# A change to a kernel

A Trainium2 kernel in Tile for eight cores. Each change is traced through the code before it is run; then its result is given, and at the end why.

## The inputs

From the reference program:

~~~python
D_MODEL = 1024
BATCH = 1
SEQ = 1024
DEPTH = 2
N_A_LAYERS = DEPTH // 2
N_B_LAYERS = DEPTH - N_A_LAYERS
CHUNK = 128
A_WIDTH = 2 * D_MODEL
A_GROUPS = 8
A_GROUP_CH = A_WIDTH // A_GROUPS
HEAD_DIM = 64
N_Q_HEADS = D_MODEL // HEAD_DIM
N_KV_HEADS = 4
Q_PER_KV = N_Q_HEADS // N_KV_HEADS
B_WIDTH = N_Q_HEADS * HEAD_DIM
KV_WIDTH = N_KV_HEADS * HEAD_DIM
WINDOW = 128
BLOCK = 128
EPS = 1e-6
kernel_name = "yoco_gmlp_swa_sink_hybrid"
_drawn_inputs = setup_float32
def setup_float32(seed: int = 0) -> dict:
    key = jax.random.key(0)
    ks = jax.random.split(key, 20)
    f32 = jnp.float32
    nrm = lambda k, shape, scale: jax.random.normal(k, shape, f32) * scale
    x = jax.random.normal(ks[0], (BATCH, SEQ, D_MODEL), f32)
    a_w_in = nrm(ks[1], (N_A_LAYERS, D_MODEL, 3 * A_WIDTH), D_MODEL ** -0.5)
    a_ln_g = 1.0 + nrm(ks[2], (N_A_LAYERS, A_WIDTH), 0.05)
    a_ln_b = nrm(ks[3], (N_A_LAYERS, A_WIDTH), 0.02)
    a_w_s = nrm(ks[4], (N_A_LAYERS, A_GROUPS, CHUNK, CHUNK), CHUNK ** -0.5)
    a_b_s = 1.0 + nrm(ks[5], (N_A_LAYERS, A_GROUPS, CHUNK), 0.1)
    a_w_out = nrm(ks[6], (N_A_LAYERS, A_WIDTH, D_MODEL), A_WIDTH ** -0.5)
    a_pre_g = 1.0 + nrm(ks[7], (N_A_LAYERS, D_MODEL), 0.05)
    a_post_g = 1.0 + nrm(ks[8], (N_A_LAYERS, D_MODEL), 0.05)
    kv_norm_g = 1.0 + nrm(ks[9], (D_MODEL,), 0.05)
    w_k = nrm(ks[10], (D_MODEL, KV_WIDTH), D_MODEL ** -0.5)
    w_v = nrm(ks[11], (D_MODEL, KV_WIDTH), D_MODEL ** -0.5)
    b_w_in = nrm(ks[12], (N_B_LAYERS, D_MODEL, 2 * B_WIDTH), D_MODEL ** -0.5)
    b_sinks = nrm(ks[13], (N_B_LAYERS, N_Q_HEADS), 0.5)
    b_w_out = nrm(ks[14], (N_B_LAYERS, B_WIDTH, D_MODEL), B_WIDTH ** -0.5)
    b_pre_g = 1.0 + nrm(ks[15], (N_B_LAYERS, D_MODEL), 0.05)
    b_post_g = 1.0 + nrm(ks[16], (N_B_LAYERS, D_MODEL), 0.05)
    return {"x": x, "a_w_in": a_w_in, "a_ln_g": a_ln_g, "a_ln_b": a_ln_b, "a_w_s": a_w_s,
            "a_b_s": a_b_s, "a_w_out": a_w_out, "a_pre_g": a_pre_g, "a_post_g": a_post_g,
            "kv_norm_g": kv_norm_g, "w_k": w_k, "w_v": w_v, "b_w_in": b_w_in, "b_sinks": b_sinks,
            "b_w_out": b_w_out, "b_pre_g": b_pre_g, "b_post_g": b_post_g}
def setup_float32(seed=0):
    import zlib
    import numpy as np
    out = dict(_drawn_inputs(seed))
    spreads = {}
    factors = {'a_ln_b': 5.672}
    for name, (base, spread) in spreads.items():
        noise = np.random.default_rng([zlib.crc32(name.encode()), seed]).standard_normal(out[name].shape)
        drawn = base * np.exp(spread * noise) if base else spread * noise
        out[name] = __import__('jax').numpy.asarray(drawn.astype(out[name].dtype))
    for name, factor in factors.items():
        out[name] = (out[name] * factor).astype(out[name].dtype)
    return out
def setup_inputs():
    return {k: jnp.asarray(v).astype(jnp.bfloat16) for k, v in setup_float32(0).items()}
~~~

## The kernel

This version passes the check below. Parts that the changes do not touch are left out, as marked.

~~~python
from contextlib import ExitStack
import numpy as np
import ml_dtypes
import concourse.bass as bass
from concourse import mybir
from concourse.libnrt import (
    PhysicalAddress,
    get_dma_mask_from_physical,
    logical_to_physical_core_id,
)
AF = mybir.ActivationFunctionType
ALU = mybir.AluOpType
AX = mybir.AxisListType
BF = mybir.dt.bfloat16
F32 = mybir.dt.float32
I16 = mybir.dt.int16
PE = mybir.EngineType.PE
POOL = mybir.EngineType.Pool
DVE = mybir.EngineType.DVE
ACT = mybir.EngineType.Activation
P = 128
D = 1024
KT = 8
EPS = 1e-6
DEPTH = 4
NH = 16
SLOPES = [2.0 ** (-8.0 * (h + 1) / NH) for h in range(NH)]
BIG = 1.0e30
def input_shard_spec():
    return {}
def _consts():
    t = np.arange(P)[:, None]
    c = np.arange(P)[None, :]
    ident = (t == c).astype(np.float32)
    triu = (t <= c).astype(np.float32)
    prevm = (c > t).astype(np.float32)
    base = np.concatenate([ident, triu, prevm], axis=1)
    near = np.where(c <= t, t - c, P + t - c).astype(np.float32)
    first = np.where(c <= t, t - c, BIG).astype(np.float32)
# ... lines 40 to 47 left out
def kernel(tc, ins, outs):
# ... lines 49 to 60 left out
    with (
        tc.sbuf_pool(name="w", bufs=1) as wp,
        tc.sbuf_pool(name="s", bufs=1) as sp,
        tc.sbuf_pool(name="r", bufs=2) as rp,
        tc.psum_pool(name="pa", bufs=2) as pa,
        ExitStack() as es,
    ):
        pb_cm = tc.psum_pool(name="pb", bufs=4)
        pb = pb_cm.__enter__()
        st_peer = sp.tile([P, 4], F32, name="st_peer")
        y_recv = sp.tile([P, D], BF, name="y_recv")
        kv_prev = sp.tile([P, 768], BF, name="kv_prev")
        gath = [sp.tile([P, D], BF, name=f"gath{i}") for i in range(1, 8)]
# ... lines 74 to 77 left out
        ) as cc:
            def send(slot, make, recv=None, acquire=()):
                for arm in tc.SwitchCoreId([POOL], n=256):
                    lg = arm.logical
# ... lines 82 to 121 left out
            def n_eng(a, b):
                return 16 if (a // 4) == (b // 4) else 8
            x_all = x_d[0]
            def rows_of(idx):
                return x_all[bass.ds(idx * P, P), :]
            x_own = sp.tile([P, D], BF, name="x_own")
            x_peer = sp.tile([P, D], BF, name="x_peer")
            base = sp.tile([P, 3 * P], BF, name="base")
            nc.scalar.dma_start(out=base[:], in_=base_d[:, :])
            gr = sp.tile([32, P], BF, name="gr")
# ... lines 132 to 135 left out
            def ld(out, in_):
                inst = nc.sync.dma_start(out=out, in_=in_)
                ins_ = inst.ins
                if len(big) >= DEPTH:
                    tc.add_manual_dep(
# ... lines 141 to 146 left out
                    )
                big.append(ins_)
            wv = wp.tile([P, KT, D], BF, tag="w0", name="wv")
            wu = wp.tile([P, KT, D], BF, tag="w1", name="wu")
            wz = wp.tile([P, KT, D], BF, tag="w2", name="wz")
            w_in_k = w_in_d[0].rearrange("(k p) n -> p k n", p=P)
            def ld_v(k):
                nc.sync.dma_start(
                    out=wv[:, k, :],
                    in_=w_in_k[:, k, bass.ds(half * D + 2 * D, D)],
                )
# ... lines 158 to 172 left out
            ws = sp.tile([P, 4, P], BF, name="ws")
            brow = sp.tile([2, D], BF, name="brow")
            trow = sp.tile([2, 512], BF, name="trow")
            nc.gpsimd.memset(brow[:], 1.0)
            rows = sp.tile([P, 4], F32, name="rows")
# ... lines 178 to 189 left out
            def ld_u(f):
                ld(
                    wu[:, :, bass.ts(f, 256)],
                    w_in_k[:, :, bass.ds(half * D + f * 256, 256)],
                )
            def ld_z(f):
                ld(
                    wz[:, :, bass.ts(f, 256)],
                    w_in_k[:, :, bass.ds(half * D + 4 * D + f * 256, 256)],
                )
# ... lines 200 to 202 left out
            wo = wp.tile([P, KT, D], BF, name="wo")
# ... lines 204 to 206 left out
            gpa = sp.tile([P, D], BF, name="gpa")
            gpb = sp.tile([P, D], BF, name="gpb")
            ld(gpa[:], ins["a_post_g"][0].partition_broadcast(P))
            ld(gpb[:], ins["b_post_g"][0].partition_broadcast(P))
            wkv = wp.tile([P, KT, 512], BF, name="wkv")
# ... lines 212 to 217 left out
            dist = sp.tile([P, P], BF, name="dist")
            sink = sp.tile([P, NH], BF, name="sink")
# ... lines 220 to 224 left out
            wq = wp.tile([P, KT, D], BF, tag="w0", name="wq")
            wzb = wp.tile([P, KT, D], BF, tag="w1", name="wzb")
# ... lines 227 to 235 left out
            wob = wp.tile([P, KT, D], BF, tag="w2", name="wob")
            wob_k = ins["b_w_out"][0].rearrange("(k p) n -> p k n", p=P)
            def ld_wob(after):
                for k in range(KT):
                    first = nc.sync.dma_start(out=wob[:, k, :], in_=wob_k[:, k, :])
                    if k == 0:
                        tc.add_manual_dep(
                            first.ins,
                            after.name,
                            mybir.DependencyInfo(
                                mybir.DependencyClass.Sync, mybir.DependencyReason.DATA
                            ),
                            reason="leave the queues to the exchange",
                        )
            ident = base[:, 0:P]
            triu = base[:, P : 2 * P]
            prevm = base[:, 2 * P : 3 * P]
            neghalf = sp.tile([P, 2], F32, name="neghalf")
            nc.gpsimd.memset(neghalf[:], -0.5)
            ones_f = sp.tile([P, P], F32, name="ones_f")
            nc.gpsimd.memset(ones_f[:], 1.0)
            ones_b = sp.tile([P, 1], BF, name="ones_b")
# ... lines 258 to 260 left out
            ident_f = sp.tile([P, P], F32, name="ident_f")
            tiny = sp.tile([P, 4], F32, name="tiny")
            warm = sp.tile([P, 512], BF, name="warm")
# ... lines 264 to 266 left out
            def keep_warm(ps, n, cols=512):
                for _ in range(n):
                    nc.tensor.matmul(
                        ps,
                        warm[:, 0:P],
                        warm[:, 0:cols],
                        start=True,
                        stop=True,
                        skip_group_check=True,
                    )
            wm = pb.tile([P, 512], F32, tag="b", name="wm")
            keep_warm(wm[:], 7)
            gains = sp.tile([P, 32], F32, name="gains")
            gps = pb.tile([P, 32], BF, tag="b", name="gps")
# ... lines 281 to 283 left out
            ssx = sp.tile([P, 2], F32, name="ssx")
            rstd_x = sp.tile([P, 2], F32, name="rstd_x")
            msx = sp.tile([P, 2], F32, name="msx")
            xTg = sp.tile([P, KT, 2, P], BF, tag="xs", name="xTg")
            v_sb = [sp.tile([P, D], BF, name=f"v_sb{i}") for i in range(2)]
            vps = [
                [pa.tile([P, 512], F32, tag="ac"[i], name=f"vps{i}{c}") for c in range(2)]
                for i in range(2)
            ]
            def x_prep(i, xt):
                sq = rp.tile([P, D], BF, tag="sq", name="sq")
                nc.scalar.activation(sq[:], xt[:], AF.Square, accum_out=ssx[:, i : i + 1])
                for q in range(2):
                    xps = pb.tile([P, 4, P], BF, tag="b", name="xps")
                    for k in range(4):
                        nc.tensor.transpose(xps[:, k, :], xt[:, bass.ts(q * 4 + k, P)], ident)
                    nc.vector.tensor_tensor(
                        xTg[:, q * 4 : q * 4 + 4, i, :],
                        xps[:],
                        gains[:, q * 4 : q * 4 + 4].unsqueeze(2).to_broadcast([P, 4, P]),
                        ALU.mult,
                    )
            def v_mm(k, i, c):
                nc.tensor.matmul(
                    vps[i][c][:],
                    xTg[:, k, i, :],
                    wv[:, k, bass.ts(c, 512)],
                    start=(k == 0),
                    stop=(k == KT - 1),
                )
            def v_k(k, i):
                for c in range(2):
                    v_mm(k, i, c)
# ... lines 317 to 321 left out
            ssxe = sp.tile([P, 1], F32, name="ssxe")
# ... lines 323 to 330 left out
            rbc = pb.tile([P, 2, P], F32, tag="b", name="rbc")
            for i in range(2):
                dg = rp.tile([P, P], F32, tag="dg", name="dg")
                nc.vector.tensor_scalar_mul(dg[:], ident_f[:], rstd_x[:, i : i + 1])
                nc.tensor.matmul(rbc[:, i, :], ones_f[:], dg[:], start=True, stop=True)
            hT = sp.tile([P, KT, 2, P], BF, tag="hh", name="hT")
            for q in range(4):
                nc.vector.tensor_tensor(
                    hT[:, q * 2 : q * 2 + 2, :, :].rearrange("p k i t -> p k (i t)"),
                    xTg[:, q * 2 : q * 2 + 2, :, :].rearrange("p k i t -> p k (i t)"),
                    rbc[:].rearrange("p i t -> p (i t)").unsqueeze(1).to_broadcast([P, 2, 256]),
                    ALU.mult,
                )
            v_k(4, 0)
            v_k(4, 1)
            gps2 = pb.tile([P, 32], BF, tag="b", name="gps2")
            nc.tensor.transpose(gps2[:, 0:32], gr[0:32, :], ident[0:32, 0:32])
            nc.vector.tensor_copy(gains[:, 8:32], gps2[:, 8:32])
            ghalf = sp.tile([P, 8], F32, name="ghalf")
# ... lines 350 to 352 left out
            wcT = sp.tile([P, 4, P], BF, name="wcT")
            wps = pb.tile([P, 4, P], BF, tag="b", name="wps")
            for g in range(4):
                nc.tensor.transpose(wps[:, g, :], ws[:, g, :], ident)
            nc.vector.tensor_tensor(
                wcT[:], wps[:], triu.unsqueeze(1).to_broadcast([P, 4, P]), ALU.mult
            )
            stats = sp.tile([P, 2, 2, 6], F32, name="stats")
            st_own = sp.tile([P, 4], F32, name="st_own")
            st_send = sp.tile([P, 4], F32, name="st_send")
# ... lines 363 to 387 left out
            def uz_mm(w, f2, name):
                ps = pb.tile([P, 2, 256], F32, tag="b", name=name)
# ... lines 390 to 400 left out
            def u_part(f2):
                ups = uz_mm(wu, f2, "ups")
                u_sb = rp.tile([P, 2, 256], BF, tag="u_sb", bufs=4, name="u_sb")
                nc.scalar.activation(u_sb[:], ups[:], AF.Gelu_apprx_tanh)
                uzs[f2] = [u_sb]
            def z_part(f2):
                zps = uz_mm(wz, f2, "zps")
                t_sb = rp.tile([P, 2, 256], BF, tag="t_sb", name="t_sb")
                nc.scalar.activation(t_sb[:], zps[:], AF.Tanh, scale=0.5)
                a_sb = rp.tile([P, 2, 256], BF, tag="a_sb", bufs=4, name="a_sb")
                nc.vector.scalar_tensor_tensor(
                    a_sb[:], t_sb[:], 1.0, zps[:], ALU.add, ALU.mult
                )
                uzs[f2].append(a_sb)
            rps = pb.tile([1, 512], F32, tag="b", name="rps")
            nc.tensor.matmul(
# ... lines 417 to 420 left out
            corr = sp.tile([P, KT, P], F32, tag="cf", name="corr")
            for q in range(2):
                cps = pb.tile([P, 4, P], F32, tag="b", name="cps")
# ... lines 424 to 434 left out
            st_m = sp.tile([P, 2], F32, name="st_m")
            st_d = sp.tile([P, 2], F32, name="st_d")
            st_v = sp.tile([P, 2], F32, name="st_v")
            ln_r = sp.tile([P, 2], F32, name="ln_r")
            ln_b = sp.tile([P, 2], F32, name="ln_b")
# ... lines 440 to 462 left out
            s_sb = sp.tile([P, KT, 2, P], BF, tag="xs", name="s_sb")
            def spatial(q):
                sps = pa.tile([P, 2, 2, P], F32, tag="a", name="sps")
# ... lines 466 to 475 left out
                for j in range(2):
                    f = 2 * q + j
                    nc.vector.scalar_tensor_tensor(
                        s_sb[:, f, :, :],
                        sps[:, j, :, :],
                        ghalf[:, f : f + 1],
                        corr[:, f, :].unsqueeze(1).to_broadcast([P, 2, P]),
                        ALU.mult,
                        ALU.add,
                    )
            y_t = [sp.tile([P, KT, P], BF, name=f"y_t{i}") for i in range(2)]
            def us_part(f2):
                us = rp.tile([P, 2, 256], BF, tag="us", name="us")
                nc.vector.tensor_tensor(
                    us[:],
                    uzs[f2][0][:],
                    s_sb[:, 2 * f2 : 2 * f2 + 2, :, :].rearrange("p j i t -> p j (i t)"),
                    ALU.mult,
                )
                uzs[f2].append(us)
            def y_part(f2, i):
                u_sb, a_sb, us = uzs[f2]
                nc.vector.tensor_tensor(
                    y_t[i][:, 2 * f2 : 2 * f2 + 2, :],
                    us[:, :, bass.ts(i, P)],
                    a_sb[:, :, bass.ts(i, P)],
                    ALU.mult,
                )
            def yprod(f2):
                us_part(f2)
                y_part(f2, 1)
# ... lines 507 to 516 left out
            z_part(2)
            spatial(3)
            y_part(2, 1)
            y_part(2, 0)
            u_part(3)
            us_part(3)
            z_part(3)
            y_part(3, 1)
            y_part(3, 0)
            distw = sp.tile([P, KT, P], BF, name="distw")
            for p in range(KT):
                nc.gpsimd.tensor_scalar_mul(distw[:, p, :], dist[:], 2.0**-p)
            nc.scalar.activation(tiny[:, 0:1], tiny[:, 1:2], AF.Exp)
            gpa32 = sp.tile([P, D], BF, name="gpa32")
            nc.vector.tensor_scalar_mul(gpa32[:], gpa[:], 32.0)
            gpb32 = sp.tile([P, D], BF, name="gpb32")
            nc.vector.tensor_scalar_mul(gpb32[:], gpb[:], 32.0)
            nsink = sp.tile([P, NH], F32, name="nsink")
            nc.vector.tensor_scalar_mul(nsink[:], sink[:], -1.0)
            lg = sp.tile([P, NH, P + 2], F32, name="lg")
            nc.vector.tensor_copy(lg[:, :, P], nsink[:])
            ppy = [pa.tile([P, 512], F32, tag="c", name=f"ppy{c}") for c in range(2)]
            cols = [(0, 512), (512, 256), (768, 256)]
            ssy = sp.tile([P, 4], F32, name="ssy")
            yg = sp.tile([P, D], BF, name="yg")
            y_out = sp.tile([P, D], BF, name="y_out")
            hps = [pb.tile([P, 4, P], F32, tag="b", name=f"hps{q}") for q in range(2)]
            def y_mm(ps, i, c0, n, fs, last):
                for f in fs:
                    nc.tensor.matmul(
                        ps[:, 0:n],
                        y_t[i][:, f, :],
                        wo[:, f, bass.ds(c0, n)],
                        start=(f == 0),
                        stop=(f == last),
                    )
            y_mm(ppy[0], 1, 0, 512, range(0, 6), 7)
            y_mm(ppy[1], 1, 512, 512, range(0, 6), 7)
            y_mm(ppy[0], 1, 0, 512, range(6, 8), 7)
            y_mm(ppy[1], 1, 512, 512, range(6, 8), 7)
            nc.scalar.copy(y_out[:, 0:512], ppy[0][:])
            nc.vector.tensor_copy(y_out[:, 512:1024], ppy[1][:])
            send(1, lambda r: [(r ^ 1, y_recv[:], y_out[:])], lambda r: 16, [y_recv[:]])
            yps = [
                pa.tile([P, 512], F32, tag="a", name="yps0"),
                pa.tile([P, 512], F32, tag="a", name="yps1"),
                pa.tile([P, 512], F32, tag="c", name="yps2"),
            ]
            yap = [yps[i][:, 0:n] for i, (c0, n) in enumerate(cols)]
            def ss_part(ps, acc):
                n = ps.shape[1]
                sqy = rp.tile([P, 512], BF, tag="sq", name="sqy")
                nc.scalar.activation(sqy[:, 0:n], ps, AF.Square, accum_out=acc)
            def rms_pow(a, name):
                r = sp.tile([P, 1], F32, name=name)
                nc.gpsimd.tensor_tensor(r[:], a, neghalf[:, 0:1], ALU.pow)
                return r
            def g_part(dst, ps, g, c0):
                n = ps.shape[1]
                nc.vector.tensor_tensor(
                    dst[:, bass.ds(c0, n)], ps, g[:, bass.ds(c0, n)], ALU.mult
                )
            sums = sp.tile([P, 2, 3], F32, name="sums")
            def yy_part(i):
                c0, n = cols[i]
                junk = rp.tile([P, 512], BF, tag="sq", name="junk")
                nc.scalar.activation(
                    junk[:, 0:n], yg[:, bass.ds(c0, n)], AF.Square, accum_out=sums[:, 0, i : i + 1]
                )
            def xy_mul(i):
                c0, n = cols[i]
                xyp = rp.tile([P, 512], BF, tag="sqx", name="xyp")
                nc.vector.tensor_tensor(
                    xyp[:, 0:n], x_own[:, bass.ds(c0, n)], yg[:, bass.ds(c0, n)], ALU.mult
                )
                return xyp
            def xy_sum(i, xyp):
                c0, n = cols[i]
                junk = rp.tile([P, 512], BF, tag="sq", name="junk")
                nc.scalar.activation(
                    junk[:, 0:n], xyp[:, 0:n], AF.Copy, scale=2.0, accum_out=sums[:, 1, i : i + 1]
                )
            def y_add(i):
                c0, n = cols[i]
                nc.tensor.matmul(
                    yap[i], ident, y_recv[:, bass.ds(c0, n)], start=False, stop=True
                )
            y_mm(yps[0], 0, 0, 512, range(KT), -1)
            for k in range(KT):
                nc.tensor.matmul(
                    hps[k // 4][:, k % 4, :],
                    x_own[:, bass.ts(k, P)],
                    ident,
                    start=(k % 4 == 0),
                    stop=False,
                    skip_group_check=True,
                )
            y_mm(yps[1], 0, 512, 256, range(KT), -1)
            y_add(0)
            y_add(1)
            ss_part(yap[0], ssy[:, 0:1])
            g_part(yg, yap[0], gpa32, 0)
            yy_part(0)
            xyp0 = xy_mul(0)
            xy_sum(0, xyp0)
            ss_part(yap[1], ssy[:, 1:2])
            g_part(yg, yap[1], gpa32, 512)
            nc.vector.tensor_scalar(
                ssy[:, 3:4], ssy[:, 0:1], ssy[:, 1:2], D * EPS, ALU.add, ALU.add
            )
            y_mm(yps[2], 0, 768, 256, range(KT), -1)
            y_add(2)
            ss_part(yap[2], ssy[:, 2:3])
            yy_part(1)
            sya = sp.tile([P, 1], F32, name="sya")
            nc.vector.tensor_tensor(sya[:], ssy[:, 2:3], ssy[:, 3:4], ALU.add)
            ry = rms_pow(sya[:], "ry")
            g_part(yg, yap[2], gpa32, 768)
            dgy = sp.tile([P, P], BF, name="dgy")
            nc.vector.tensor_scalar_mul(dgy[:], ident, ry[:, 0:1])
            xyp1 = xy_mul(1)
            xyp2 = xy_mul(2)
            yy_part(2)
            xy_sum(1, xyp1)
            xy_sum(2, xyp2)
            keep = pb.tile([P, 512], F32, tag="b", name="keep")
            keep_warm(keep[:], 6)
            for q in range(2):
                for j in range(4):
                    k = q * 4 + j
                    nc.tensor.matmul(
                        hps[q][:, j, :],
                        yg[:, bass.ts(k, P)],
                        dgy[:],
                        start=False,
                        stop=True,
                        skip_group_check=True,
                    )
            keep_warm(keep[:], 2)
            hkq = sp.tile([P, 2, KT, P], BF, tag="hh", name="hkq")
            hTk = hkq[:, 0]
            hTq = hkq[:, 1]
            def hk_part(q):
                nc.vector.tensor_tensor(
                    hTk[:, q * 4 : q * 4 + 4, :],
                    hps[q][:],
                    gains[:, 16 + q * 4 : 20 + q * 4].unsqueeze(2).to_broadcast([P, 4, P]),
                    ALU.mult,
                )
            def hq_part(q):
                for j in range(4):
                    k = q * 4 + j
                    nc.scalar.activation(
                        hTq[:, k, :], hps[q][:, j, :], AF.Copy, scale=gains[:, 24 + k : 25 + k]
                    )
            hk_part(0)
            hk_part(1)
            hq_part(0)
            hq_part(1)
            ssh = sp.tile([P, 4], F32, name="ssh")
            nc.vector.tensor_reduce(ssh[:, 0:2], sums[:], AX.X, ALU.add)
            nc.vector.scalar_tensor_tensor(
                ssh[:, 2:3], ssh[:, 0:1], ry[:, 0:1], ssh[:, 1:2], ALU.mult, ALU.add
            )
            nc.vector.scalar_tensor_tensor(
                ssh[:, 3:4], ssh[:, 2:3], ry[:, 0:1], ssxe[:], ALU.mult, ALU.add
            )
            rh = rms_pow(ssh[:, 3:4], "rh")
            rh32 = sp.tile([P, 1], F32, name="rh32")
            nc.vector.tensor_scalar_mul(rh32[:], rh[:], 32.0)
            rh16 = sp.tile([P, 1], F32, name="rh16")
            nc.vector.tensor_scalar_mul(rh16[:], rh[:], 16.0)
            kps2 = pa.tile([P, 256], F32, tag="a", name="kps2")
            vps2 = pa.tile([P, 256], F32, tag="a", name="vps2")
            for q in range(2):
                for c, ps in enumerate((kps2, vps2)):
                    for k in range(4 * q, 4 * q + 4):
                        nc.tensor.matmul(
                            ps[:],
                            hTk[:, k, :],
                            wkv[:, k, bass.ts(c, 256)],
                            start=(k == 0),
                            stop=(k == KT - 1),
                        )
            kv = sp.tile([P, 768], BF, name="kv")
            nc.vector.tensor_scalar_mul(
                kv[:, 0:512].rearrange("p (j u d) -> p j u d", j=4, u=2),
                kps2[:]
                .rearrange("p (j d) -> p j d", j=4)
                .unsqueeze(2)
                .to_broadcast([P, 4, 2, 64]),
                rh32[:, 0:1],
            )
# ... lines 710 to 719 left out
            rhi = sp.tile([P, 1], F32, name="rhi")
            nc.vector.reciprocal(rhi[:], rh32[:])
            srh = sp.tile([P, 2], F32, name="srh")
            nc.vector.tensor_scalar_mul(srh[:], rows[:, 0:2], rh32[:, 0:1])
            dist_r = sp.tile([P, KT, P], F32, tag="xs", name="dist_r")
            for q in range(2):
                nc.scalar.activation(
                    dist_r[:, 4 * q : 4 * q + 4, :],
                    distw[:, 4 * q : 4 * q + 4, :],
                    AF.Copy,
                    scale=rhi[:, 0:1],
                )
            h1 = sp.tile([P, D], F32, tag="cf", name="h1")
            def h1_part(c):
                nc.vector.scalar_tensor_tensor(
                    h1[:, bass.ts(c, 512)],
                    yg[:, bass.ts(c, 512)],
                    ry[:, 0:1],
                    x_own[:, bass.ts(c, 512)],
                    ALU.mult,
                    ALU.add,
                )
            qT = sp.tile([P, KT, P], BF, name="qT")
            def q_mm(b, qps, js):
                for j in js:
                    p = b * 4 + j
                    for k in range(KT):
                        nc.tensor.matmul(
                            qps[:, j, :],
                            wq[:, k, bass.ts(p, P)],
                            hTq[:, k, :],
                            start=(k == 0),
                            stop=(k == KT - 1),
                        )
            def q_out(b, qps, j0, n):
                nc.scalar.activation(
                    qT[:, b * 4 + j0 : b * 4 + j0 + n, :],
                    qps[:, j0 : j0 + n, :],
                    AF.Copy,
                    scale=rows[:, 2:3],
                )
            kT = sp.tile([P, 4, 2, P], BF, name="kT")
            vd = sp.tile([P, 256], BF, name="vd")
            def kt_part(src, u):
                kps = pa.tile([P, 4, P], BF, tag="a", name="kps")
                for j in range(4):
                    nc.tensor.transpose(kps[:, j, :], src[:, bass.ts(j, P)], ident)
                nc.vector.tensor_copy(kT[:, :, u, :], kps[:])
            sz = sp.tile([P, NH, 64], BF, name="sz")
            def z_mm(c, zp, ks):
                for k in ks:
                    nc.tensor.matmul(
                        zp[:],
                        hTq[:, k, :],
                        wzb[:, k, bass.ts(c, 512)],
                        start=(k == 0),
                        stop=(k == KT - 1),
                    )
            tzs = {}
            def z_tanh(c, zp):
                tzs[c] = rp.tile([P, 512], BF, tag="tz", name="tz")
                nc.scalar.activation(tzs[c][:], zp[:], AF.Tanh, scale=rh16[:, 0:1])
            def z_out(c, zp, a=0, b=8):
                nc.vector.scalar_tensor_tensor(
                    sz[:, c * 8 + a : c * 8 + b, :].rearrange("p h d -> p (h d)"),
                    tzs[c][:, 64 * a : 64 * b],
                    1.0,
                    zp[:, 64 * a : 64 * b],
                    ALU.add,
                    ALU.mult,
                )
            negm = sp.tile([P, NH], F32, name="negm")
            den = sp.tile([P, NH], F32, name="den")
            rr = sp.tile([P, NH], F32, name="rr")
            pm_mask = prevm.bitcast(I16).unsqueeze(1).to_broadcast([P, 4, P])
            y2 = sp.tile([P, D], BF, name="y2")
            y2T = sp.tile([P, KT, P], BF, name="y2T")
            pexp = sp.tile([P, NH, P + 2], BF, name="pexp")
            szr = sp.tile([P, NH, 64], BF, name="szr")
            pTs = {}
            pb_cm.__exit__(None, None, None)
            pt = es.enter_context(tc.psum_pool(name="pt", bufs=2))
            def att_qk(j):
                att = pt.tile([P, 2, 2, 2, P], F32, tag="t", name="att")
                for i in range(2):
                    for par in range(2):
                        ps = slice(par * 64, par * 64 + 64)
                        nc.tensor.matmul(
                            att[:, par, i, :, :].rearrange("p u t -> p (u t)"),
                            qT[ps, 2 * j + i, :],
                            kT[ps, j, :, :].rearrange("p u t -> p (u t)"),
                            start=True,
                            stop=True,
                            skip_group_check=True,
                        )
                return att
            def att_cp(att):
                a4 = att[:].rearrange("p r i u t -> p (r i) u t")
                nc.vector.copy_predicated(a4[:, :, 0, :], pm_mask, a4[:, :, 1, :])
            def att_min(j, att, n):
                i, par = n // 2, n % 2
                h = 4 * j + n
                nc.vector.tensor_tensor_reduce(
                    lg[:, h, 0:P],
                    att[:, par, i, 0, :],
                    dist_r[:, 2 * j + i, :],
                    srh[:, par : par + 1],
                    nsink[:, h : h + 1],
                    ALU.add,
                    ALU.min,
                    negm[:, h : h + 1],
                )
            def att_exp(h):
                nc.scalar.activation(
                    pexp[:, h, 0 : P + 1],
                    lg[:, h, 0 : P + 1],
                    AF.Exp,
                    bias=negm[:, h : h + 1],
                    scale=-1.0,
                    accum_out=den[:, h : h + 1],
                )
            def att_soft(j, att):
                for n in range(4):
                    att_min(j, att, n)
                for n in range(4):
                    att_exp(4 * j + n)
            def att_rr(h0, n=4):
                hb = slice(h0, h0 + n)
                nc.vector.reciprocal(rr[:, hb], den[:, hb])
            def att_sz(h0, n=4):
                hb = slice(h0, h0 + n)
                nc.gpsimd.tensor_tensor(
                    szr[:, hb, :],
                    sz[:, hb, :],
                    rr[:, hb].unsqueeze(2).to_broadcast([P, n, 64]),
                    ALU.mult,
                )
            def att_pt(h0, n=4, ptp=None):
                if ptp is None:
                    ptp = pa.tile([P, 4, P], BF, tag="c", name="ptp")
                for i in range(n):
                    nc.tensor.transpose(ptp[:, i, :], pexp[:, h0 + i, 0:P], ident)
                pTs[h0] = ptp
            def att_pte(h0, copy, n=4):
                pT = rp.tile([P, 4, P], BF, tag="pT", name="pT")
                copy(pT[:, 0:n, :], pTs[h0][:, 0:n, :])
                pTs[h0] = pT
            def att_mask(h0, eng, n=4):
                pTo = rp.tile([P, 4, P], BF, tag="pTo", name="pTo")
                eng.tensor_tensor(
                    pTo[:, 0:n, :],
                    pTs[h0][:, 0:n, :],
                    triu.unsqueeze(1).to_broadcast([P, n, P]),
                    ALU.mult,
                )
                pTs[h0] = (pTs[h0], pTo)
            def att_o(h0, n=4):
                pT, pTo = pTs[h0]
                j = h0 // 4
                ot = pa.tile([P, 512], F32, tag="c", name="ot")
                ops = ot[:, 0:256].rearrange("p (h d) -> p h d", h=4)
                for i in range(n):
                    nc.tensor.matmul(
                        ops[:, i, :],
                        pT[:, i, :],
                        kv_prev[:, 512 + j * 64 : 576 + j * 64],
                        start=(i == 0),
                        stop=False,
                        skip_group_check=True,
                    )
                for i in range(n):
                    nc.tensor.matmul(
                        ops[:, i, :],
                        pTo[:, i, :],
                        vd[:, j * 64 : j * 64 + 64],
                        start=False,
                        stop=True,
                        skip_group_check=True,
                    )
                pTs[h0] = ot
            def att_y(h0, n=4):
                nc.vector.scalar_tensor_tensor(
                    y2[:, 64 * h0 : 64 * (h0 + n)],
                    pTs[h0][:, 0 : 64 * n],
                    rh16[:, 0:1],
                    szr[:, h0 : h0 + n, :].rearrange("p h d -> p (h d)"),
                    ALU.mult,
                    ALU.mult,
                )
            def att_yT(h0, n=4):
                k0, m = h0 // 2, n // 2
                tps = pTs[h0][:, 256:384].bitcast(BF).rearrange("p (i t) -> p i t", i=2)
                for i in range(m):
                    nc.tensor.transpose(tps[:, i, :], y2[:, bass.ts(k0 + i, P)], ident)
                pTs[h0] = tps
            def att_yTe(h0, n=4, copy=nc.scalar.copy):
                k0, m = h0 // 2, n // 2
                copy(y2T[:, k0 : k0 + m, :], pTs[h0][:, 0:m, :])
            zout = []
            def out_mm(h0, n=4):
                if not zout:
                    zout.append(pa.tile([P, 512], F32, tag="a", name="zout0")[:])
                    zt = pt.tile([P, 2, 2, 2, P], F32, tag="t", name="zout1")
                    zout.append(zt[:, 0].rearrange("p i u t -> p (i u t)"))
                for c in range(2):
                    for k in range(h0 // 2, (h0 + n) // 2):
                        nc.tensor.matmul(
                            zout[c],
                            y2T[:, k, :],
                            wob[:, k, bass.ts(c, 512)],
                            start=(k == 0),
                            stop=(k == KT - 1),
                        )
            qps0 = pa.tile([P, 4, P], F32, tag="c", name="qps")
            q_mm(0, qps0, (0, 1))
            q_mm(0, qps0, (2, 3))
            q_out(0, qps0, 0, 4)
            kt_part(kv, 0)
            h1_part(0)
            qps1 = pa.tile([P, 4, P], F32, tag="c", name="qps")
            kt_part(kv_prev, 1)
            nc.gpsimd.tensor_tensor(vd[:], kv[:, 512:768], kv_prev[:, 512:768], ALU.subtract)
            q_mm(1, qps1, (0,))
            att0 = att_qk(0)
            att_cp(att0)
            att1 = att_qk(1)
            q_mm(1, qps1, (1,))
            q_out(1, qps1, 0, 2)
            att_soft(0, att0)
            zp0 = pa.tile([P, 512], F32, tag="a", name="zp")
            z_mm(0, zp0, range(0, 6))
            att_pt(0)
            att_pte(0, nc.scalar.copy)
            att_mask(0, nc.gpsimd)
            z_mm(0, zp0, range(6, 8))
            z_tanh(0, zp0)
            att_cp(att1)
            att_soft(1, att1)
            att2 = att_qk(2)
            q_mm(1, qps1, (2, 3))
            q_out(1, qps1, 2, 2)
            att_rr(0)
            z_out(0, zp0)
            att_sz(0)
            att_cp(att2)
            att_pt(4)
            att_o(0)
            att_soft(2, att2)
            zp1 = pa.tile([P, 512], F32, tag="a", name="zp")
            z_mm(1, zp1, range(0, 4))
            att3 = att_qk(3)
            z_mm(1, zp1, range(4, 8))
            z_tanh(1, zp1)
            att_rr(4)
            att_pte(4, nc.vector.tensor_copy)
            att_mask(4, nc.gpsimd)
            att_sz(4)
            att_y(0)
            att_pt(8)
            att_yT(0)
            att_yTe(0)
            att_pte(8, nc.scalar.copy)
            att_mask(8, nc.gpsimd)
            att_cp(att3)
            att_rr(8)
            att_soft(3, att3)
            att_o(4)
            out_mm(0)
            att_y(4)
            ptx = pt.tile([P, 2, 2, 2, P], F32, tag="t", name="ptx")
            ptv = ptx[:].rearrange("p r i u t -> p r (i u t)").bitcast(BF)
            pt3 = [
                ptv[:, i, 0:512].rearrange("p (n t) -> p n t", n=4) for i in range(2)
            ]
            att_pt(12, 2, pt3[0])
            att_yT(4)
            att_pte(12, nc.scalar.copy, 2)
            att_yTe(4)
            z_out(1, zp1, 0, 4)
            att_sz(8)
            z_out(1, zp1, 4, 8)
            att_rr(12)
            att_sz(12)
            att_pt(14, 2, pt3[1])
            att_pte(14, nc.scalar.copy, 2)
            out_mm(4)
            att_o(8)
            att_mask(12, nc.vector, 2)
            att_mask(14, nc.vector, 2)
            att_y(8)
            att_yT(8)
            att_yTe(8)
            att_o(12, 2)
            att_y(12, 2)
            att_o(14, 2)
            att_y(14, 2)
            out_mm(8)
            att_yT(12, 2)
            att_yTe(12, 2)
            att_yT(14, 2)
            att_yTe(14, 2)
            out_mm(12, 2)
            out_mm(14, 2)
            h1_part(1)
            sso = sp.tile([P, 2], F32, name="sso")
            og = sp.tile([P, D], BF, name="og")
            ss_part(zout[0], sso[:, 0:1])
            g_part(og, zout[0], gpb32, 0)
            ss_part(zout[1], sso[:, 1:2])
            soa = sp.tile([P, 1], F32, name="soa")
            nc.vector.tensor_scalar(
                soa[:], sso[:, 0:1], sso[:, 1:2], D * EPS, ALU.add, ALU.add
            )
            ro = rms_pow(soa[:], "ro")
            g_part(og, zout[1], gpb32, 512)
            fin = sp.tile([P, D], BF, name="fin")
            for c in range(2):
                nc.vector.scalar_tensor_tensor(
                    fin[:, bass.ts(c, 512)],
                    og[:, bass.ts(c, 512)],
                    ro[:, 0:1],
                    h1[:, bass.ts(c, 512)],
                    ALU.mult,
                    ALU.add,
                )
            final_gather(fin)
            nc.sync.dma_start(out=out_d[0, 0:P, :], in_=fin[:], cond=(1 - notzero))
            for r in (1, 2, 4, 5, 6, 3, 7):
                nc.sync.dma_start(
                    out=out_d[0, r * P : (r + 1) * P, :],
                    in_=gath[r - 1][:],
                    cond=(1 - notzero),
                )
            order.__exit__(None, None, None)
~~~

## The check

Each version is built for the chip and then run in the instruction-level simulator with its race detector on. The run must end, and the outputs must be finite and agree with the reference within bounds. A version can fail by a data race, a semaphore race, a deadlock, NaN or inf, wrong values, a read of memory that it has not written, or a refusal by the build. The simulator fills memory that was never written with NaN and refuses most reads of bytes that still belong to an earlier tile. Tile gives a tile its slot at its first write; tiles of one tag take their slots in the order in which the code first writes them, while other ready work may be reordered; a deadlock over slots is found when the kernel is built. The race detector takes semaphore waits and drains, with what follows from them, as order. Queue order serves between TensorE's matmuls and transposes, except in the row-tile case below; on another engine it does not order a compute instruction's write after an earlier compute instruction's read, whatever the distance. It also counts as data races, when nothing orders them, two engines on one PSUM bank and 32-partition quadrant, reads included; two matmuls from different row tiles of one tiling mode into one bank and quadrant; and two Pool instructions in which different Q7 cores both read or both write the same 16 partitions, the cores being counted from each operand's start partition. A wait on an engine's compute instruction covers its earlier compute instructions. Most reads of SBUF or PSUM bytes last written under another tensor's name are refused, padding included.

## Change 1, to the kernel above

~~~diff
--- before.py
+++ after.py
@@ -585,7 +585,7 @@
                 )
             def xy_mul(i):
                 c0, n = cols[i]
-                xyp = rp.tile([P, 512], BF, tag="sqx", name="xyp")
+                xyp = rp.tile([P, 512], BF, tag="sqx", bufs=3, name="xyp")
                 nc.vector.tensor_tensor(
                     xyp[:, 0:n], x_own[:, bass.ds(c0, n)], yg[:, bass.ds(c0, n)], ALU.mult
                 )
@@ -616,9 +616,6 @@
             y_add(1)
             ss_part(yap[0], ssy[:, 0:1])
             g_part(yg, yap[0], gpa32, 0)
-            yy_part(0)
-            xyp0 = xy_mul(0)
-            xy_sum(0, xyp0)
             ss_part(yap[1], ssy[:, 1:2])
             g_part(yg, yap[1], gpa32, 512)
             nc.vector.tensor_scalar(
@@ -627,11 +624,14 @@
             y_mm(yps[2], 0, 768, 256, range(KT), -1)
             y_add(2)
             ss_part(yap[2], ssy[:, 2:3])
+            yy_part(0)
             yy_part(1)
             sya = sp.tile([P, 1], F32, name="sya")
             nc.vector.tensor_tensor(sya[:], ssy[:, 2:3], ssy[:, 3:4], ALU.add)
             ry = rms_pow(sya[:], "ry")
             g_part(yg, yap[2], gpa32, 768)
+            xyp0 = xy_mul(0)
+            xy_sum(0, xyp0)
             dgy = sp.tile([P, P], BF, name="dgy")
             nc.vector.tensor_scalar_mul(dgy[:], ident, ry[:, 0:1])
             xyp1 = xy_mul(1)
@@ -791,21 +791,23 @@
             negm = sp.tile([P, NH], F32, name="negm")
             den = sp.tile([P, NH], F32, name="den")
             rr = sp.tile([P, NH], F32, name="rr")
-            pm_mask = prevm.bitcast(I16).unsqueeze(1).to_broadcast([P, 4, P])
+            pm_mask = prevm.bitcast(I16).unsqueeze(1).to_broadcast([P, 2, P])
             y2 = sp.tile([P, D], BF, name="y2")
             y2T = sp.tile([P, KT, P], BF, name="y2T")
             pexp = sp.tile([P, NH, P + 2], BF, name="pexp")
             szr = sp.tile([P, NH, 64], BF, name="szr")
             pTs = {}
             pb_cm.__exit__(None, None, None)
-            pt = es.enter_context(tc.psum_pool(name="pt", bufs=2))
+            pt = es.enter_context(tc.psum_pool(name="pt", bufs=4))
             def att_qk(j):
-                att = pt.tile([P, 2, 2, 2, P], F32, tag="t", name="att")
+                att = []
                 for i in range(2):
+                    a = pt.tile([P, 2, 2, P], F32, tag="t", name="att")
+                    att.append(a)
                     for par in range(2):
                         ps = slice(par * 64, par * 64 + 64)
                         nc.tensor.matmul(
-                            att[:, par, i, :, :].rearrange("p u t -> p (u t)"),
+                            a[:, par, :, :].rearrange("p u t -> p (u t)"),
                             qT[ps, 2 * j + i, :],
                             kT[ps, j, :, :].rearrange("p u t -> p (u t)"),
                             start=True,
@@ -814,14 +816,14 @@
                         )
                 return att
             def att_cp(att):
-                a4 = att[:].rearrange("p r i u t -> p (r i) u t")
-                nc.vector.copy_predicated(a4[:, :, 0, :], pm_mask, a4[:, :, 1, :])
+                for a in att:
+                    nc.vector.copy_predicated(a[:, :, 0, :], pm_mask, a[:, :, 1, :])
             def att_min(j, att, n):
                 i, par = n // 2, n % 2
                 h = 4 * j + n
                 nc.vector.tensor_tensor_reduce(
                     lg[:, h, 0:P],
-                    att[:, par, i, 0, :],
+                    att[i][:, par, 0, :],
                     dist_r[:, 2 * j + i, :],
                     srh[:, par : par + 1],
                     nsink[:, h : h + 1],
@@ -861,11 +863,11 @@
                     nc.tensor.transpose(ptp[:, i, :], pexp[:, h0 + i, 0:P], ident)
                 pTs[h0] = ptp
             def att_pte(h0, copy, n=4):
-                pT = rp.tile([P, 4, P], BF, tag="pT", name="pT")
+                pT = rp.tile([P, 4, P], BF, tag="pT", bufs=4, name="pT")
                 copy(pT[:, 0:n, :], pTs[h0][:, 0:n, :])
                 pTs[h0] = pT
             def att_mask(h0, eng, n=4):
-                pTo = rp.tile([P, 4, P], BF, tag="pTo", name="pTo")
+                pTo = rp.tile([P, 4, P], BF, tag="pTo", bufs=4, name="pTo")
                 eng.tensor_tensor(
                     pTo[:, 0:n, :],
                     pTs[h0][:, 0:n, :],
@@ -873,10 +875,11 @@
                     ALU.mult,
                 )
                 pTs[h0] = (pTs[h0], pTo)
-            def att_o(h0, n=4):
+            def att_o(h0, n=4, ot=None):
                 pT, pTo = pTs[h0]
                 j = h0 // 4
-                ot = pa.tile([P, 512], F32, tag="c", name="ot")
+                if ot is None:
+                    ot = pa.tile([P, 512], F32, tag="c", name="ot")
                 ops = ot[:, 0:256].rearrange("p (h d) -> p h d", h=4)
                 for i in range(n):
                     nc.tensor.matmul(
@@ -919,8 +922,7 @@
             def out_mm(h0, n=4):
                 if not zout:
                     zout.append(pa.tile([P, 512], F32, tag="a", name="zout0")[:])
-                    zt = pt.tile([P, 2, 2, 2, P], F32, tag="t", name="zout1")
-                    zout.append(zt[:, 0].rearrange("p i u t -> p (i u t)"))
+                    zout.append(pt.tile([P, 512], F32, tag="t", name="zout1")[:])
                 for c in range(2):
                     for k in range(h0 // 2, (h0 + n) // 2):
                         nc.tensor.matmul(
@@ -934,8 +936,8 @@
             q_mm(0, qps0, (0, 1))
             q_mm(0, qps0, (2, 3))
             q_out(0, qps0, 0, 4)
+            h1_part(0)
             kt_part(kv, 0)
-            h1_part(0)
             qps1 = pa.tile([P, 4, P], F32, tag="c", name="qps")
             kt_part(kv_prev, 1)
             nc.gpsimd.tensor_tensor(vd[:], kv[:, 512:768], kv_prev[:, 512:768], ALU.subtract)
@@ -962,14 +964,13 @@
             z_out(0, zp0)
             att_sz(0)
             att_cp(att2)
-            att_pt(4)
-            att_o(0)
             att_soft(2, att2)
             zp1 = pa.tile([P, 512], F32, tag="a", name="zp")
             z_mm(1, zp1, range(0, 4))
+            att_pt(4)
+            att_o(0)
             att3 = att_qk(3)
             z_mm(1, zp1, range(4, 8))
-            z_tanh(1, zp1)
             att_rr(4)
             att_pte(4, nc.vector.tensor_copy)
             att_mask(4, nc.gpsimd)
@@ -977,41 +978,46 @@
             att_y(0)
             att_pt(8)
             att_yT(0)
-            att_yTe(0)
             att_pte(8, nc.scalar.copy)
             att_mask(8, nc.gpsimd)
+            att_yTe(0)
             att_cp(att3)
             att_rr(8)
-            att_soft(3, att3)
-            att_o(4)
+            for n in range(4):
+                att_min(3, att3, n)
+            att_exp(12)
+            att_exp(13)
+            z_tanh(1, zp1)
+            att_exp(14)
+            att_exp(15)
+            zout.append(pa.tile([P, 512], F32, tag="a", name="zout0")[:])
+            zout.append(pt.tile([P, 512], F32, tag="t", name="zout1")[:])
+            att_o(4, 4, pt.tile([P, 512], F32, tag="t", name="ot"))
             out_mm(0)
             att_y(4)
-            ptx = pt.tile([P, 2, 2, 2, P], F32, tag="t", name="ptx")
-            ptv = ptx[:].rearrange("p r i u t -> p r (i u t)").bitcast(BF)
-            pt3 = [
-                ptv[:, i, 0:512].rearrange("p (n t) -> p n t", n=4) for i in range(2)
-            ]
-            att_pt(12, 2, pt3[0])
+            pt12 = pt.tile([P, 4, P], BF, tag="t", name="ptp")
+            att_pt(12, 2, pt12)
+            att_o(8)
             att_yT(4)
             att_pte(12, nc.scalar.copy, 2)
-            att_yTe(4)
             z_out(1, zp1, 0, 4)
             att_sz(8)
             z_out(1, zp1, 4, 8)
+            att_yTe(4, 4, nc.vector.tensor_copy)
             att_rr(12)
             att_sz(12)
-            att_pt(14, 2, pt3[1])
+            pt14 = pt.tile([P, 4, P], BF, tag="t", name="ptp")
+            att_pt(14, 2, pt14)
             att_pte(14, nc.scalar.copy, 2)
             out_mm(4)
-            att_o(8)
             att_mask(12, nc.vector, 2)
+            att_y(8)
             att_mask(14, nc.vector, 2)
-            att_y(8)
             att_yT(8)
             att_yTe(8)
             att_o(12, 2)
+            att_o(14, 2, pa.tile([P, 512], F32, tag="a", name="ot"))
             att_y(12, 2)
-            att_o(14, 2)
             att_y(14, 2)
             out_mm(8)
             att_yT(12, 2)
~~~

### Trace

1. The diff, hunk by hunk.
- `xy_mul`: SBUF tag `sqx` goes from 2 to 3 slots of 1 KiB.
- `yy_part(0)`, `xy_mul(0)` and `xy_sum(0, xyp0)` move later; tags `sq` and `sqx`, tile `sums`.
- `pm_mask` is broadcast to `[P, 2, P]`. Pool `pt` goes from 2 to 4 buffers. `att_qk` makes two one-bank tiles `[P, 2, 2, P]`, one per `i`, in place of one two-bank tile.
- `att_cp` and `att_min` index these two tiles.
- Tags `pT` and `pTo` go to 4 slots.
- `att_o` takes an optional `ot`. `zout1` becomes a one-bank tile of tag `t`.
- `h1_part(0)` moves before `kt_part(kv, 0)`.
- The schedule moves `att_pt(4)`, `att_o(0)`, `z_tanh(1)`, `att_yTe(0)`, `att_yTe(4)`, `att_o(8)`, `att_y(8)` and `att_o(14)`. `att_soft(3)` is unrolled around `z_tanh`. New tiles are `ot` for heads 4 to 7 (tag `t`), `pt12` and `pt14` (tag `t`), and `ot` for head 14 (tag `a`).

2. `xyp` and the moved sums. `xyp0`, `xyp1` and `xyp2` take three slots. `xy_mul(0)` reads `yg[:, 0:512]`, which `g_part(yg, yap[0], gpa32, 0)` wrote earlier in the code. `sums` columns 0 to 2 of both rows are all written before `nc.vector.tensor_reduce(ssh[:, 0:2], sums[:], ...)`. Every producer still precedes its reader.

3. PSUM space. `pa` has tags `a` and `c` with 2 slots each, so 4 banks. `pt` held 2 × 4 KiB before, which is 4 banks. Now its tiles are 2·2·128·4 = 2048 bytes, so 4 slots are 4 banks. The total is 8 of 8, so no refusal arises there.

4. SBUF growth is 1 + 2 + 2 = 5 KiB per partition. Does it fit? The printed `w` tiles take 48 + 16 + 8 = 72 KiB, the printed `s` tiles about 94 KiB and the `r` tags about 30 KiB, so about 196 KiB against the 208 KiB or so usable. Some allocations may sit in left-out lines, so the total is not exact, but nothing printed exceeds the limit.

5. Layout of the scores before and after. Before, `att[:, par, i, :, :]` of `[P, 2, 2, 2, P]` had a `par` stride of 2·2·128·4 = 2048 bytes, so `par` 0 lay in the tile's first bank and `par` 1 in its second. Now `a[:, par, :, :]` of `[P, 2, 2, P]` has a `par` stride of 2·128·4 = 1024 bytes. For j=0, i=0, `par` 0 covers bytes 0 to 1023 and `par` 1 bytes 1024 to 2047 of the same bank, on all four quadrants.

6. Which rows of the array do those matmuls use? `ps = slice(par * 64, par * 64 + 64)` selects the partitions of `qT[ps, 2 * j + i, :]` and `kT[ps, j, :, :]`. With `par` 0 the operands start at partition 0 with K=64; with `par` 1 they start at partition 64 with K=64. These are two row tiles, at rows 0 and 64, of one tiling mode. The output has 128 partitions in both cases, so no quadrant separates them.

7. Does anything order the pair? The two matmuls follow each other in the inner `par` loop. The first depends on `qT` and `kT`, and the second on the same tensors through other partitions. Neither reads the other's output, and no other engine's instruction lies between them that the second must wait for. The Trainium skill's PSUM page says that different row tiles may not access one PSUM bank at the same time, that software must synchronise them, and that two such writes into one bank × quadrant raise a collision. Queue order serves between TensorE instructions except across row tiles of one tiling mode that write one bank and quadrant. Tile supplies only queue order for two TensorE instructions, so it adds no wait. `skip_group_check=True` concerns accumulation groups, not this.

8. A middle and the last trip. For j=0, i=1 the second tile repeats the pair on its own bank with `qT[.., 1, :]`. For j=1, 2 and 3 the same pair falls on each of two banks. That gives eight same-bank pairs in all, each of 256 fp32 columns. The disjoint columns do not help, since the rule is by bank and quadrant. The old layout put the two row tiles in different banks, and that separation is gone.

9. Could something earlier stop the build, such as a slot cycle? Tag `t` first writes run `att0` (2), `att1` (2), `att2` (2), `att3` (2), `ot`(4), `zout1`, `pt12`, `pt14`. `att2` takes the slots that `att_soft(0, att0)` frees, and `att3` those that `att_soft(1, att1)` frees. `ot`(4) and `zout1` take those of `att2` after `att_soft(2, att2)`. `pt12` and `pt14` take those of `att3` after the four `att_min(3, att3, n)`. Every releasing reader is written before the next first write.

10. Tag `c`: `qps0`, `qps1`, `ptp`(0), `ptp`(4), `ot`(0), `ptp`(8), `ot`(8), `ot`(12). `ptp`(4) follows `att_pte(0)`, and `ot`(0) follows `q_out(1, qps1, 2, 2)`. `ptp`(8) follows `att_pte(4)`. `ot`(8) and `ot`(12) follow `att_pte(8)` and `att_yTe(0)`. Tag `a`: `zp1` replaces a `kps`, `zout0` follows `z_out(0, zp0)`, and `ot`(14) follows `z_out(1, zp1, 4, 8)`. No cycle appears.

11. Remaining reads. `att_cp` writes `a[:, :, 0, :]` from `a[:, :, 1, :]` with a matching `[P, 2, P]` mask, and both halves are written by the matmuls. `att_min` reads `att[i][:, par, 0, :]`, the same head mapping as before. `att_o(8)` comes after `att_mask(8, nc.gpsimd)`. `att_y(8)` comes after `att_sz(8)`. `att_rr(12)` comes after `att_exp(15)`. `pt12` and `pt14` are each read only at `0:2`, which their two transposes write. The values and the initialisation hold.

12. Weighing: the slot chains, operands and sources close, and the SBUF growth seems to fit. The fault met first, in `att0 = att_qk(0)`, is the pair of row-tiled matmuls at rows 0 and 64 writing one PSUM bank in all quadrants with nothing ordering them. It does not hinge on the schedule, since nothing but queue order joins the pair on any schedule. The forecast is a data race reported on the `att` tile.

Verdict before the run: it fails with a data race (chance of passing: 3 in 100).

### Result

The version failed with a data race.

~~~text
concourse.bass_interp.WorkerRaceCondition: Worker process crashed during simulation: 1 (exit code 1), 6 (exit code 1)
Worker 1 raised bass_rust.PsumBankConflict: PSUM bank conflict (core 0): PE WRITE(att_2384) and the earlier PE WRITE(att_2384) both use PSUM bank 4, partitions 0-31, and nothing orders them: the earlier instruction is PE instruction #694 and engine PE is only synchronized with PE instructions through #676. PSUM collision: two Tensor Engine matmuls from different row tiles (stationary operands at SBUF partitions 0 and 64, tiling mode 64x128) write the same PSUM bank quadrant (partitions 0-127 and 0-127) without ordering. The PE array runs different row tiles of one tiling mode concurrently; on  [cut]
Prior Instruction I-2385 :  PE Matmult wait:S[DVE_88]>=87 out=[dt.float32@att_2384_set:[[512, 128], [1, 256]]] in=[dt.bfloat16@kT_2313_set:[[1024, 64], [1, 256]], dt.bfloat16@qT_2312_set:[[1024, 64], [1, 128]]] start_tensor_calc=True stop_tensor_calc=True tile_size=(64, 128) tile_position=(0, 0) ldweights=False  layer=timed_kernel
Current Instruction I-2386 :  PE Matmult out=[dt.float32@att_2384_set+256:[[512, 128], [1, 256]]] in=[dt.bfloat16@kT_2313_set+65536:[[1024, 64], [1, 256]], dt.bfloat16@qT_2312_set+65536:[[1024, 64], [1, 128]]] start_tensor_calc=True stop_tensor_calc=True tile_size=(64, 128) tile_position=(64, 0) ldweights=False  update:S[PE_88]+=10 layer=timed_kernel
Prior Instruction Traceback:
File "kernel.py", line 945, in kernel
att0 = att_qk(0)
File "kernel.py", line 809, in att_qk
nc.tensor.matmul(
~~~

## Trying a fix

Steps 5 to 7 found this fault: I-2385 at tile_position (0, 0) and I-2386 at (64, 0), the latter writing att_2384_set+256, are the two `par` matmuls of `att0`, both in PSUM bank 4. The repair needs one tile per `par`, each holding both `i`.

~~~diff
--- before.py
+++ after.py
@@ -801,12 +801,12 @@
             pt = es.enter_context(tc.psum_pool(name="pt", bufs=4))
             def att_qk(j):
-                att = []
+                att = [
+                    pt.tile([P, 2, 2, P], F32, tag="t", name="att") for _ in range(2)
+                ]
                 for i in range(2):
-                    a = pt.tile([P, 2, 2, P], F32, tag="t", name="att")
-                    att.append(a)
                     for par in range(2):
                         ps = slice(par * 64, par * 64 + 64)
                         nc.tensor.matmul(
-                            a[:, par, :, :].rearrange("p u t -> p (u t)"),
+                            att[par][:, i, :, :].rearrange("p u t -> p (u t)"),
                             qT[ps, 2 * j + i, :],
                             kT[ps, j, :, :].rearrange("p u t -> p (u t)"),
@@ -824,5 +824,5 @@
                 nc.vector.tensor_tensor_reduce(
                     lg[:, h, 0:P],
-                    att[i][:, par, 0, :],
+                    att[par][:, i, 0, :],
                     dist_r[:, 2 * j + i, :],
                     srh[:, par : par + 1],
~~~

Each bank now takes only one row tile, rows 0 or rows 64, and queue order serves within it. Four tiles of 2048 bytes still fill four banks. Reusing a slot waits for the vector reads, so a changed row tile is ordered too. The `par` 0 tile is freed by `att_min` with n=2 instead of n=1, which closes no slot cycle. The remaining risk is a second fault in the moved tail that the first one hid. Chance of passing: 90 in 100.

The patched version passed the check.

The run confirms that one tile per `par` passes the check; the patched version was not run on a chip. The patch cures the fault and keeps the split, the four buffers and the new schedule. Among the dependencies that differ from change 1: `att_cp` on the first tile now also waits for an `i` = 1 matmul. "Each bank now takes only one row tile" is true of the score tiles only: `ot` and `zout1` later use the same slots with full-height operands. No other printed place needs mending.

## Why change 1 failed

The rule that decides the case is the one on the Trainium skill's PSUM page: two matmuls from different row tiles of one tiling mode may not write one bank and quadrant unordered. Before the change, the 2048-byte stride of `par` protected the same two matmuls.

A chip would be harmed (not run): the skill page measured a collision error, status 1004, for such writes at four or more fp32 columns, and these have 256.

The trace in hindsight. The cause was reached before the run: steps 5 to 7 decided it, and they hold. Recounted: 4 × 2 = 8 same-bank pairs; `pt` 4 banks plus `pa` 4 is 8; SBUF growth 1 + 2 + 2 = 5 KiB, already counted in the 30 of about 72 + 94 + 30 KiB. Step 4 left its total open because of left-out lines. Change 1 had been built when the simulator stopped it, which settles the questions of steps 4, 9 and 10 about space and slot cycles; the patched version, with the same slot counts and pools, was built too. No second fault showed.

To carry over. When a PSUM tile is split or its dimensions regrouped, recompute in bytes which bank each matmul writes, and check that matmuls of one tiling mode whose operands start at different row-tile partitions (here 0 and 64) still write different banks or different quadrants, or that something other than queue order keeps them apart.
